# A change to a kernel

A Trainium2 kernel in Tile. Each change is traced through the code before it is run; then its result is given, and at the end why.

## The inputs

From the reference program:

~~~python
D_MODEL = 1024
BATCH = 1
SEQ = 256
DEPTH = 1
DEC_BATCH = 1
DEC_SEQ = 2048
PAST_LEN = 128
GLA_HEADS = 4
GLA_WIDTH = D_MODEL // 2
GLA_DV = GLA_WIDTH // GLA_HEADS
GLA_DK = GLA_DV // 2
GLA_KWIDTH = GLA_HEADS * GLA_DK
GLA_GATE_RANK = 16
GLA_GATE_TAU = 16.0
GLA_CHUNK = 64
SGU_HEADS = 4
SGU_WIDTH = D_MODEL // 4
SGU_HEAD_DIM = SGU_WIDTH // SGU_HEADS
SGU_CHUNK = 128
POOL_WINDOWS = (2, 4, 8, 16)
POOL_GROUPS = len(POOL_WINDOWS)
POOL_WIDTH = D_MODEL // 4
POOL_GROUP_DIM = POOL_WIDTH // POOL_GROUPS
MIX_WIDTH = GLA_WIDTH + SGU_WIDTH + POOL_WIDTH
D_FF = ((8 * D_MODEL // 3 + 127) // 128) * 128
EPS = 1e-6
IN_PARTS = (GLA_KWIDTH, GLA_KWIDTH, GLA_WIDTH, GLA_WIDTH, 2 * GLA_GATE_RANK,
            SGU_WIDTH, SGU_WIDTH, POOL_WIDTH)
IN_WIDTH = sum(IN_PARTS)
IN_SPLITS = tuple(int(s) for s in np.cumsum(IN_PARTS)[:-1])
kernel_name = "hybrid_gla_sgu_pool_encoder"
_first_inputs = setup_inputs
_narrow_inputs = setup_inputs
~~~

The reference program's inputs, by name, type and shape:

~~~text
x_prompt: float32 [1, 256, 1024]
x_sample: float32 [1, 2048, 1024]
norm1_g: float32 [1, 1024]
w_in: float32 [1, 1024, 2336]
gla_gate_w2: float32 [1, 2, 16, 256]
gla_gate_b: float32 [1, 2, 256]
gla_norm_g: float32 [1, 512]
sgu_ln_g: float32 [1, 256]
sgu_ln_b: float32 [1, 256]
sgu_w: float32 [1, 4, 128, 128]
sgu_b: float32 [1, 4, 128]
pool_w: float32 [1, 4, 64, 64]
pool_scale: float32 [1, 256]
w_o: float32 [1, 1024, 1024]
norm2_g: float32 [1, 1024]
w_ffn_in: float32 [1, 1024, 5632]
conv_w: float32 [1, 3, 2816]
conv_b: float32 [1, 2816]
w_ffn_out: float32 [1, 2816, 1024]
norm_f: float32 [1024]
~~~

## The kernel

This version passes the check below.

~~~python
import heapq
from contextlib import ExitStack
import numpy as np
import concourse.bass as bass
import concourse.tile as tile
from concourse import mybir
from concourse._compat import with_exitstack
F32 = mybir.dt.float32
F32R = mybir.dt.float32r
U8 = mybir.dt.uint8
AF = mybir.ActivationFunctionType
ALU = mybir.AluOpType
PSUM = bass.MemoryType.PSUM
DRAM = bass.MemoryType.DRAM
P = 128
D = 1024
KD = D // P
S_SAMPLE = 2048
S_PROMPT = 256
T = S_SAMPLE + S_PROMPT
NT = T // P
DFF = 2816
NJ = DFF // P
EPS = 1e-6
W1C = 1312
W2C = 1024
NRAW = 4
G1 = (0, 512, 896, 1312)
PARTS = (5, 5, 4, 4, 4)
CW = 388
C_ID = 0
C_TF = 128
C_TB = 256
C_MF = 384
C_MB = 512
C_CI = 640
C_IW = 642
C_EL = 644
C_ER = 660
C_N = 676
V_G1 = 0
V_SO = 8
V_G2 = 16
V_NF = 24
V_SB = 32
V_CW = 36
V_CB = V_CW + 3 * NJ
V_N = V_CB + NJ
BLOCKS = [
    [[(0, S_SAMPLE, 1280, 384)], [(0, S_SAMPLE, 1664, 384)]],
    [[(0, S_SAMPLE, 512, 384)], [(0, S_SAMPLE, 896, 384)]],
    [[(0, S_SAMPLE, 0, 384)], [(0, S_SAMPLE, 384, 128), (S_SAMPLE, S_PROMPT, 0, 256)]],
]
SUPERS = [(12, 4), (8, 4), (16, 2), (4, 4), (0, 4)]
class Pipe:
    def __init__(self):
        self.pos, self.n, self.heap = 0, 0, []
    def add(self, gen, delay=0):
        self.n += 1
        heapq.heappush(self.heap, (self.pos + delay, self.n, gen))
    def step(self):
        at, n, gen = heapq.heappop(self.heap)
        try:
            d = next(gen)
        except StopIteration:
            return
        heapq.heappush(self.heap, (max(at, self.pos) + d, n, gen))
    def tick(self):
        self.pos += 1
        while self.heap and self.heap[0][0] <= self.pos:
            self.step()
    def flush(self):
        while self.heap:
            self.step()
@with_exitstack
def trunk(ctx: ExitStack, tc: tile.TileContext, xT, wa, wb, gw2, gb, rows, wsT, plw, wo, w1, w2, vec, cst, yT):
    nc = tc.nc
    V, SC, GP, TE, SY = nc.vector, nc.scalar, nc.gpsimd, nc.tensor, nc.sync
    const = ctx.enter_context(tc.tile_pool(name="const", bufs=1))
    rawp = ctx.enter_context(tc.tile_pool(name="rawp", bufs=NRAW, side="right"))
    psp = ctx.enter_context(tc.tile_pool(name="psp", bufs=1, space=PSUM))
    dr = ctx.enter_context(tc.tile_pool(name="dr", bufs=1, space=DRAM))
    ctx.enter_context(tc.manual_schedule(engines={mybir.EngineType.PE}))
    def ps(name):
        return psp.tile([P, 512], F32, tag="ps", name=name, bufs=5)
    def pmt(name):
        return psp.tile([P, 512], F32, tag="pm", name=name, bufs=3)
    def rawt(name):
        return rawp.tile([P, 1024], F32, tag="raw", name=name)
    d_q = [dr.tile([P, 512], F32, name=f"dq{i}") for i in range(NT)]
    d_o = [dr.tile([P, 512], F32, name=f"do{i}") for i in range(NT)]
    d_e = [dr.tile([P, 512], F32, name=f"de{i}") for i in range(NT)]
    d_c = [dr.tile([P, 2, 2, P], F32, name=f"dc{i}") for i in range(NT)]
    d_w = [dr.tile([P, KD, P], F32, name=f"dw{c}") for c in range(KD)]
    d_x = {s: dr.tile([P, KD, n * P], F32, name=f"dx{s}") for s, n in SUPERS}
    cs = const.tile([P, C_N], F32, name="cs")
    vc = const.tile([P, V_N], F32, name="vc")
    ident = cs[:, C_ID:C_ID + P]
    tri = const.tile([P, 2, P], F32R, name="tri")
    msk = const.tile([P, 2, P], U8, name="msk")
    ones = const.tile([P, P], F32, name="ones")
    V.memset(ones, 1.0)
    mhalf = const.tile([P, 8], F32, name="mhalf")
    V.memset(mhalf, -0.5)
    rr = const.tile([P, NT], F32, name="rr")
    rh = const.tile([P, NT], F32, name="rh")
    cc = const.tile([P, NT, 4], F32, name="cc")
    def split(hi, lo, src, scale=None):
        if scale is None:
            SC.activation(hi, src, AF.Copy)
            V.tensor_tensor(out=lo, in0=src, in1=hi.bitcast(F32), op=ALU.subtract)
        else:
            SC.activation(hi, src, AF.Copy, scale=scale)
            V.scalar_tensor_tensor(out=lo, in0=src, scalar=scale, in1=hi.bitcast(F32),
                                   op0=ALU.mult, op1=ALU.subtract)
    def mm3(out, lh, ll, rhs_h, rhs_l, first, last):
        TE.matmul(out, lh, rhs_h, start=first, stop=False)
        TE.matmul(out, lh, rhs_l, start=False, stop=False)
        TE.matmul(out, ll, rhs_h, start=False, stop=last)
    h4 = lambda t_: t_.rearrange("p (h d) -> p h d", h=4)
    v4 = lambda t_: t_.rearrange("p (h e d) -> p h e d", h=4, e=2)
    pipe = Pipe()
    SC.preload_act_table_set("natural_log_exp_and_others")
    pre = {}
    def pool(name, bufs, side=None):
        return tc.alloc_tile_pool(name=name, bufs=bufs, side=side, reuse_waits="tile")
    xpool = pool("xpool", 2)
    if True:
        w1p = pool("s1w", 1)
        wp = w1p
        s1p = pool("s1", 2, "right")
        sp = s1p
        wh = [wp.tile([P, 2, W1C], F32R, name=f"wk{k}") for k in range(KD)]
        XW = 16 + P
        PAD = 8
        xs, post = {}, {}
        def load1(i):
            xt = xpool.tile([P, KD, P], F32, tag="xt", name="xt")
            SY.dma_start(out=xt, in_=xT[i])
            xs[i] = [xt]
        def prep1(i):
            xt = xs[i][0]
            xh = xpool.tile([P, KD, P], F32R, tag="xh", name="xh")
            xl = xpool.tile([P, KD, P], F32R, tag="xl", name="xl")
            split(xh, xl, xt)
            sq = sp.tile([P, KD, P], F32, tag="sq", name="sq", bufs=1)
            SC.activation(sq, xt, AF.Square)
            GP.tensor_tensor(out=sq[:, 0:4], in0=sq[:, 0:4], in1=sq[:, 4:8], op=ALU.add)
            GP.tensor_tensor(out=sq[:, 0:2], in0=sq[:, 0:2], in1=sq[:, 2:4], op=ALU.add)
            GP.tensor_tensor(out=sq[:, 0], in0=sq[:, 0], in1=sq[:, 1], op=ALU.add)
            xs[i] = (xh, xl, sq)
        load1(0)
        SY.dma_start(out=cs, in_=cst)
        SY.dma_start(out=vc, in_=vec)
        HW1 = W1C // 2
        for k in range(KD):
            for a in range(2):
                raw = rawt("rawa")
                SY.dma_start(out=raw[:, 0:HW1], in_=wa[k][:, a * HW1:(a + 1) * HW1])
                split(wh[k][:, 0, a * HW1:(a + 1) * HW1], wh[k][:, 1, a * HW1:(a + 1) * HW1], raw[:, 0:HW1],
                      vc[:, V_G1 + k:V_G1 + k + 1])
            if k == 0:
                prep1(0)
        load1(1)
        V.tensor_copy(tri[:, 0, :], cs[:, C_TF:C_TF + P])
        V.tensor_copy(tri[:, 1, :], cs[:, C_TB:C_TB + P])
        V.tensor_copy(msk[:, 0, :], cs[:, C_MF:C_MF + P])
        V.tensor_copy(msk[:, 1, :], cs[:, C_MB:C_MB + P])
        zr = rawt("zr")[0:98]
        for r in range(3):
            SY.dma_start(out=zr[32 * r:32 * r + 32, 0:512], in_=gw2)
        SY.dma_start(out=zr[96:98, 0:512], in_=gb)
        zw = sp.tile([98, 512], F32R, name="zw", bufs=1)
        SC.activation(zw, zr[:, 0:512], AF.Copy)
        V.tensor_tensor(out=zw[32:64], in0=zr[32:64, 0:512], in1=zw[32:64].bitcast(F32), op=ALU.subtract)
        zl = sp.tile([98, 512], F32R, tag="qd", name="zl")
        V.tensor_tensor(out=zl[96:98], in0=zr[96:98, 0:512], in1=zw[96:98].bitcast(F32), op=ALU.subtract)
        SY.dma_start(out=zw[97:98].bitcast(F32), in_=zl[97:98].bitcast(F32))
        pw = sp.tile([P, 2, P], F32, name="pw", bufs=1)
        SY.dma_start(out=pw, in_=plw)
        NZ = 2
        af = [sp.tile([P, 512], F32, name=f"af{i}", bufs=1) for i in range(NZ)]
        ab = [sp.tile([P, 512], F32, name=f"ab{i}", bufs=1) for i in range(NZ)]
        for t_ in af + ab:
            GP.memset(t_, 0.0)
        lrs = [sp.tile([98, P], F32R, name=f"lrs{i}", bufs=1) for i in range(NZ)]
        for t_ in lrs:
            GP.memset(t_[96:98].bitcast(F32), 1.0)
        def stat1(i):
            pss = ps("pss")
            TE.matmul(pss[:, 0:1], xs[i][2][:, 0], ones[:, 0:1], start=True, stop=True)
            ms = sp.tile([P, 1], F32, tag="ms", name="ms")
            V.tensor_scalar(out=ms, in0=pss[:, 0:1], scalar1=1.0 / D, scalar2=EPS, op0=ALU.mult, op1=ALU.add)
            GP.tensor_tensor(out=rr[:, i:i + 1], in0=ms, in1=mhalf[:, 0:1], op=ALU.pow)
            GP.tensor_scalar(out=rh[:, i:i + 1], in0=rr[:, i:i + 1], scalar1=0.5, scalar2=None, op0=ALU.mult)
        def main1(i):
            xh, xl, _ = xs[i]
            p1 = sp.tile([P, W1C], F32, tag="p1", name="p1")
            pm = [pmt(f"pm{g}") for g in range(3)]
            def mm(k, g):
                c0, c1 = G1[g], G1[g + 1]
                mm3(pm[g][:, 0:c1 - c0], xh[:, k], xl[:, k], wh[k][:, 0, c0:c1], wh[k][:, 1, c0:c1], k == 0, k == KD - 1)
                pipe.tick()
            def evac(g):
                c0, c1 = G1[g], G1[g + 1]
                SC.activation(p1[:, c0:c1], pm[g][:, 0:c1 - c0], AF.Copy, scale=rr[:, i:i + 1])
            if i in (0, NT - 1):
                for k in range(KD):
                    for g in (2, 0, 1):
                        mm(k, g)
                    if k == 4:
                        stat1(i)
                for g in (2, 0, 1):
                    evac(g)
                pipe.add(post1(i, p1), 2)
            else:
                for g in (2, 0, 1):
                    for k in range(KD):
                        mm(k, g)
                        if g == 2 and k == 2:
                            stat1(i)
                    evac(g)
                    if g == 2:
                        pipe.add(post1(i, p1), 3)
            return p1
        state = {}
        def post1(i, p1):
            first_of = i in (0, 16)
            last_of = i in (15, 17)
            qv = p1[:, 0:256].rearrange("p (h e d) -> p h e d", h=4, e=1)
            kv = p1[:, 256:512].rearrange("p (h e d) -> p h e d", h=4, e=1)
            vv = p1[:, 512:1024].rearrange("p (h d) -> p h d", h=4)
            lr3 = sp.tile([P, 3, 32], F32, tag="lr3", name="lr3", bufs=1)
            V.tensor_copy(lr3, p1[:, 1024:1056].rearrange("p (e r) -> p e r", e=1).to_broadcast([P, 3, 32]))
            pt = ps("plr")
            TE.transpose(pt[0:96, 0:P], lr3.rearrange("p e r -> p (e r)"), ident)
            for b in range(2):
                TE.transpose(pt[:, (b + 1) * P:(b + 2) * P], p1[:, 1056 + b * P:1056 + (b + 1) * P], ident)
            ls = lrs[i % NZ]
            SC.activation(ls[0:96], pt[0:96, 0:P], AF.Copy)
            V.tensor_tensor(out=ls[64:96], in0=pt[64:96, 0:P], in1=ls[64:96].bitcast(F32), op=ALU.subtract)
            xp = sp.tile([P, 2, 2 * PAD + P], F32, tag="xp", name="xp", bufs=3)
            SC.activation(xp[:, :, PAD:PAD + P], pt[:, P:3 * P].rearrange("p (b t) -> p b t", b=2), AF.Copy)
            yield 4
            pz = ps("pz")
            TE.matmul(pz, ls, zw, start=True, stop=True)
            e1 = sp.tile([P, 512], F32, tag="e1", name="e1", bufs=1)
            SC.activation(e1, pz, AF.Abs)
            SC.activation(e1, e1, AF.Exp, scale=-1.0)
            SC.activation(e1, e1, AF.Ln, bias=1.0)
            la = sp.tile([P, 512], F32, tag="la", name="la", bufs=1)
            V.scalar_tensor_tensor(out=la, in0=pz, scalar=0.0, in1=e1, op0=ALU.min, op1=ALU.subtract)
            lah = sp.tile([P, 512], F32R, tag="lah", name="lah", bufs=1)
            lal = sp.tile([P, 512], F32R, tag="lal", name="lal", bufs=1)
            split(lah, lal, la)
            if first_of:
                GP.memset(xp[:, :, 0:PAD], 0.0)
            else:
                pv_ = state["xp"]
                GP.tensor_copy(xp[:, :, 0:PAD], pv_[:, :, P:P + PAD])
                GP.tensor_copy(pv_[:, :, PAD + P:2 * PAD + P], xp[:, :, PAD:2 * PAD])
                pool_tile(i - 1, pv_, i - 1 in (0, 16), False)
            state["xp"] = xp
            if last_of:
                GP.memset(xp[:, :, PAD + P:2 * PAD + P], 0.0)
                pool_tile(i, xp, False, True)
            yield 9
            pg = ps("pg")
            pgv = v4(pg)
            for e in range(2):
                for n, lx in enumerate((lah, lal)):
                    TE.matmul(pgv[:, :, e], tri[:, e], v4(lx)[:, :, e], start=(n == 0), stop=(n == 1),
                              skip_group_check=True)
            pd = ps("pd")
            for h in range(4):
                TE.matmul(pd[:, 2 * h:2 * h + 2], la[:, h * P:(h + 1) * P], cs[:, C_CI:C_CI + 2], start=True, stop=True)
            qd = sp.tile([P, 512], F32, tag="qd", name="qd")
            kd = sp.tile([P, 512], F32, tag="kd", name="kd")
            SC.activation(qd, pg, AF.Exp)
            SC.activation(kd, pg, AF.Exp, scale=-1.0)
            ee = sp.tile([P, 4, 2], F32, tag="ee", name="ee")
            SC.activation(ee, pd[:, 0:8].rearrange("p (h c) -> p h c", h=4), AF.Exp)
            for e in range(2):
                V.scalar_tensor_tensor(out=v4(qd)[:, :, e], in0=qv[:, :, 0], scalar=0.125, in1=v4(qd)[:, :, e],
                                       op0=ALU.mult, op1=ALU.mult)
            V.tensor_tensor(out=v4(kd), in0=kv.to_broadcast([P, 4, 2, 64]), in1=v4(kd), op=ALU.mult)
            if not first_of:
                V.tensor_tensor(out=cc[:, i - 1], in0=state["ee"][:, :, 1], in1=ee[:, :, 0], op=ALU.mult)
            state["ee"] = ee
            yield 6
            ptq, ptk = ps("ptq"), ps("ptk")
            for h in range(4):
                TE.transpose(ptq[:, h * P:(h + 1) * P], qd[:, h * P:(h + 1) * P], ident)
            for h in range(4):
                TE.transpose(ptk[:, h * P:(h + 1) * P], kd[:, h * P:(h + 1) * P], ident)
            qT = sp.tile([P, 512], F32, tag="qT", name="qT")
            kT = sp.tile([P, 512], F32, tag="kT", name="kT", bufs=1)
            SC.activation(qT, ptq, AF.Copy)
            V.tensor_copy(kT, ptk)
            GP.dma_start(out=d_q[i], in_=qT)
            pu = ps("pu")
            for h in range(4):
                TE.matmul(pu[:, h * P:(h + 1) * P], kd[:, h * P:(h + 1) * P], vv[:, h], start=True, stop=True)
            nx = None
            if not last_of:
                nx = sp.tile([P, 512], F32, tag="sx", name="sx")
            if first_of:
                SC.activation(nx[0:64], pu[0:64], AF.Copy)
            else:
                sx = state["sx"]
                SC.activation(sx[64:128], pu[64:128], AF.Copy)
                V.tensor_tensor(out=h4(sx), in0=h4(sx), in1=cc[:, i - 1].rearrange("p (h e) -> p h e", e=1).to_broadcast([P, 4, P]),
                                op=ALU.mult)
                GP.dma_start(out=d_e[i - 1], in_=sx)
                if nx is not None:
                    V.tensor_tensor(out=nx[0:64], in0=pu[0:64], in1=sx[0:64], op=ALU.add)
            state["sx"] = nx
            yield 4
            a0, a1 = af[i % NZ], ab[i % NZ]
            for e, at in ((0, a0), (1, a1)):
                pa = ps(f"pa{e}")
                for h in range(4):
                    TE.matmul(pa[:, h * P:(h + 1) * P], kT[64 * e:64 * e + 64, h * P:(h + 1) * P],
                              qT[64 * e:64 * e + 64, h * P:(h + 1) * P], start=True, stop=True)
                V.copy_predicated(h4(at), msk[:, e:e + 1].to_broadcast([P, 4, P]), h4(pa))
            at = sp.tile([P, 512], F32, tag="at", name="at", bufs=1)
            V.tensor_tensor(out=at, in0=a0, in1=a1, op=ALU.add)
            yield 6
            po = ps("po")
            for h in range(4):
                TE.matmul(po[:, h * P:(h + 1) * P], at[:, h * P:(h + 1) * P], vv[:, h], start=True, stop=True)
            os_ = sp.tile([P, 512], F32, tag="os", name="os", bufs=1)
            SC.activation(os_, po, AF.Copy)
            GP.dma_start(out=d_o[i], in_=os_)
        def pool_tile(i, xp, first, last):
            W = 2 * PAD + P
            s2 = sp.tile([P, 2, W], F32, tag="s2", name="s2", bufs=1)
            s4 = sp.tile([P, 2, W], F32, tag="s4", name="s4", bufs=1)
            s8 = sp.tile([P, W], F32, tag="s8", name="s8", bufs=1)
            s16 = sp.tile([P, W], F32, tag="s16", name="s16", bufs=1)
            V.tensor_tensor(out=s2[:, :, 1:W], in0=xp[:, :, 0:W - 1], in1=xp[:, :, 1:W], op=ALU.add)
            V.tensor_tensor(out=s4[:, :, 2:W - 1], in0=s2[:, :, 1:W - 2], in1=s2[:, :, 3:W], op=ALU.add)
            V.tensor_tensor(out=s8[:, 4:W - 3], in0=s4[:, 1, 2:W - 5], in1=s4[:, 1, 6:W - 1], op=ALU.add)
            V.tensor_tensor(out=s16[:, PAD:PAD + P], in0=s8[:, 4:4 + P], in1=s8[:, 12:12 + P], op=ALU.add)
            dd = sp.tile([P, 2, P], F32, tag="dd", name="dd", bufs=1)
            for (r0, b, sw) in ((0, 0, s2[:, 0]), (64, 0, s4[:, 0]), (0, 1, s8), (64, 1, s16)):
                r = slice(r0, r0 + 64)
                if first:
                    V.tensor_tensor(out=sw[r, PAD:PAD + 8], in0=sw[r, PAD:PAD + 8],
                                    in1=cs[r, C_EL + 8 * b:C_EL + 8 * b + 8], op=ALU.mult)
                if last:
                    V.tensor_tensor(out=sw[r, PAD + P - 8:PAD + P], in0=sw[r, PAD + P - 8:PAD + P],
                                    in1=cs[r, C_ER + 8 * b:C_ER + 8 * b + 8], op=ALU.mult)
                V.scalar_tensor_tensor(out=dd[r, b], in0=sw[r, PAD:PAD + P], scalar=cs[r, C_IW + b:C_IW + b + 1],
                                       in1=xp[r, b, PAD:PAD + P], op0=ALU.mult, op1=ALU.subtract)
            co = sp.tile([P, 2, 2, P], F32R, tag="co", name="co", bufs=1)
            split(co[:, 0], co[:, 1], dd)
            GP.dma_start(out=d_c[i], in_=co.bitcast(F32))
        def wo_prep(c):
            raw = rawt("rawo")
            rv = raw.rearrange("p (k n) -> p k n", k=KD)
            SY.dma_start(out=rv, in_=wo[c])
            yield 8
            V.tensor_tensor(out=rv, in0=rv, in1=vc[:, V_SO:V_SO + KD].rearrange("p (k e) -> p k e", e=1).to_broadcast([P, KD, P]),
                            op=ALU.mult)
            yield 8
            pf = ps("pf")
            for b in range(2):
                TE.matmul(pf[:, b * P:(b + 1) * P], pw[:, b], rv[:, 6 + b], start=True, stop=True)
            SC.activation(raw[:, 6 * P:8 * P], pf[:, 0:2 * P], AF.Copy)
            GP.dma_start(out=d_w[c], in_=rv)
        for i in range(NT):
            if i + 2 < NT:
                load1(i + 2)
            if i + 1 < NT:
                prep1(i + 1)
            if 2 <= i < 2 + KD:
                pipe.add(wo_prep(i - 2), 1)
            if i >= 12 and len(pre) < NRAW:
                k = len(pre)
                pre[k] = rawt("rawb")
                SY.dma_start(out=pre[k], in_=wb[k])
            main1(i)
        w1p.release()
    if True:
        w2p = pool("s2w", 1)
        wp = w2p
        s2p = pool("s2", 2)
        sp2 = s2p
        wh = [wp.tile([P, 2, W2C], F32R, name=f"vk{k}") for k in range(KD)]
        ws = wp.tile([P, 4, P], F32, name="ws")
        rw = wp.tile([P, 512], F32, name="rw")
        xs, ld = {}, {}
        ready = pipe.pos + 34
        def hold(d):
            return max(d, ready - pipe.pos)
        def load2(i):
            xt = xpool.tile([P, KD, P], F32, tag="xt", name="xt2")
            SY.dma_start(out=xt, in_=xT[i])
            first_of, last_of = i in (0, 16), i in (15, 17)
            sl = sp2.tile([P, 512], F32, tag="sl", name="sl", bufs=3)
            if last_of:
                GP.memset(sl[64:128], 0.0)
            else:
                SY.dma_start(out=sl[64:128], in_=d_e[i][64:128])
            if first_of:
                GP.memset(sl[0:64], 0.0)
            else:
                SY.dma_start(out=sl[0:64], in_=d_e[i - 1][0:64])
            qT = sp2.tile([P, 512], F32, tag="qT", name="qT2")
            SY.dma_start(out=qT, in_=d_q[i])
            oi = sp2.tile([P, 512], F32, tag="oi", name="oi")
            SY.dma_start(out=oi, in_=d_o[i])
            xh = xpool.tile([P, KD, P], F32R, tag="xh", name="xh2")
            xl = xpool.tile([P, KD, P], F32R, tag="xl", name="xl2")
            split(xh, xl, xt)
            if not last_of:
                pv_ = ld[i + 1][0]
                for h in range(4):
                    V.scalar_tensor_tensor(out=sl[64:128, h * P:(h + 1) * P], in0=pv_[64:128, h * P:(h + 1) * P],
                                           scalar=cc[64:128, i, h:h + 1], in1=sl[64:128, h * P:(h + 1) * P],
                                           op0=ALU.mult, op1=ALU.add)
            xs[i] = (xh, xl)
            ld[i] = (sl, qT, oi)
        def gla2(i, box):
            sl, qT, oi = ld[i]
            po = ps("po2")
            for h in range(4):
                TE.matmul(po[:, h * P:(h + 1) * P], qT[:, h * P:(h + 1) * P], sl[:, h * P:(h + 1) * P], start=True, stop=True)
            V.tensor_tensor(out=oi, in0=po, in1=oi, op=ALU.add)
            sq = sp2.tile([P, 512], F32, tag="sq", name="sq2", bufs=1)
            SC.activation(sq, oi, AF.Square)
            so = sp2.tile([P, 4], F32, tag="so", name="so")
            V.tensor_reduce(out=so, in_=h4(sq), axis=mybir.AxisListType.X, op=ALU.add)
            V.tensor_scalar(out=so, in0=so, scalar1=1.0 / P, scalar2=EPS, op0=ALU.mult, op1=ALU.add)
            GP.tensor_tensor(out=so, in0=so, in1=mhalf[:, 0:4], op=ALU.pow)
            V.tensor_scalar(out=so, in0=so, scalar1=rh[:, i:i + 1], scalar2=None, op0=ALU.mult)
            box["so"] = so
            return
            yield 0
        def sgu2(i, pm, get, t0):
            uv = sp2.tile([P, 512], F32, tag="uv", name="uv")
            SC.activation(uv, pm, AF.Gelu_apprx_tanh, scale=rr[:, i:i + 1])
            bs = sp2.tile([P, 8], F32, tag="bs", name="bs")
            V.bn_stats(out=bs[:, 0:6], in_=uv[:, 256:512])
            mv = sp2.tile([P, 2], F32, tag="mv", name="mv")
            V.bn_aggr(out=mv, in_=bs[:, 0:6])
            V.tensor_scalar(out=mv[:, 1:2], in0=mv[:, 1:2], scalar1=EPS, scalar2=None, op0=ALU.add)
            GP.tensor_tensor(out=mv[:, 1:2], in0=mv[:, 1:2], in1=mhalf[:, 0:1], op=ALU.pow)
            vn = sp2.tile([P, 256], F32, tag="vn", name="vn")
            V.tensor_scalar(out=vn, in0=uv[:, 256:512], scalar1=mv[:, 0:1], scalar2=mv[:, 1:2],
                            op0=ALU.subtract, op1=ALU.mult)
            V.tensor_tensor(out=vn, in0=vn, in1=rw[:, 0:256], op=ALU.mult)
            V.tensor_tensor(out=vn, in0=vn, in1=rw[:, 256:512], op=ALU.add)
            yield 8
            pb = ps("pb")
            for h in range(4):
                TE.matmul(pb[:, h * 64:(h + 1) * 64], ws[:, h], vn[:, h * 64:(h + 1) * 64], start=True, stop=True)
            for h in range(4):
                V.scalar_tensor_tensor(out=uv[:, h * 64:(h + 1) * 64], in0=pb[:, h * 64:(h + 1) * 64],
                                       scalar=vc[:, V_SB + h:V_SB + h + 1], in1=uv[:, h * 64:(h + 1) * 64],
                                       op0=ALU.add, op1=ALU.mult)
            yield hold(4)
            mh, ml = get()
            pt = ps("ptu")
            for b in range(2):
                TE.transpose(pt[:, b * P:(b + 1) * P], uv[:, b * P:(b + 1) * P], ident)
            split(mh[:, 4:6, t0:t0 + P], ml[:, 4:6, t0:t0 + P], pt[:, 0:256].rearrange("p (b t) -> p b t", t=P))
        def gate2(i, pm, box, get, t0):
            oi, so = ld[i][2], box["so"]
            th = sp2.tile([P, 512], F32, tag="th", name="th")
            SC.activation(th, pm, AF.Tanh, scale=rh[:, i:i + 1])
            V.scalar_tensor_tensor(out=th, in0=th, scalar=1.0, in1=pm, op0=ALU.add, op1=ALU.mult)
            for h in range(4):
                V.scalar_tensor_tensor(out=th[:, h * P:(h + 1) * P], in0=oi[:, h * P:(h + 1) * P],
                                       scalar=so[:, h:h + 1], in1=th[:, h * P:(h + 1) * P], op0=ALU.mult, op1=ALU.mult)
            yield hold(6)
            mh, ml = get()
            pt = ps("ptg")
            for b in range(4):
                TE.transpose(pt[:, b * P:(b + 1) * P], th[:, b * P:(b + 1) * P], ident)
            split(mh[:, 0:4, t0:t0 + P], ml[:, 0:4, t0:t0 + P], pt.rearrange("p (b t) -> p b t", t=P))
        def pool2(i, get, t0):
            mh, ml = get()
            SY.dma_start(out=mh[:, 6:8, t0:t0 + P].bitcast(F32), in_=d_c[i][:, 0])
            SY.dma_start(out=ml[:, 6:8, t0:t0 + P].bitcast(F32), in_=d_c[i][:, 1])
            return
            yield
        def main2(i, n, get, t0):
            pipe.add(pool2(i, get, t0), hold(6))
            xh, xl = xs[i]
            box = {}
            pipe.add(gla2(i, box), 2)
            pm = [pmt(f"qm{g}") for g in range(2)]
            def mm(k, g):
                mm3(pm[g], xh[:, k], xl[:, k], wh[k][:, 0, g * 512:(g + 1) * 512], wh[k][:, 1, g * 512:(g + 1) * 512],
                    k == 0, k == KD - 1)
                pipe.tick()
            if n == 0:
                for k in range(KD):
                    for g in (1, 0):
                        mm(k, g)
                pipe.add(sgu2(i, pm[1], get, t0))
            else:
                for k in range(KD):
                    mm(k, 1)
                pipe.add(sgu2(i, pm[1], get, t0))
                for k in range(KD):
                    mm(k, 0)
            pipe.add(gate2(i, pm[0], box, get, t0))
        def wo_load(c):
            raw = rawt("rawp")
            rv = raw.rearrange("p (k n) -> p k n", k=KD)
            SY.dma_start(out=rv, in_=d_w[c])
            oh = box2["o"].tile([P, KD, P], F32R, tag="oh", name="oh")
            ol = box2["o"].tile([P, KD, P], F32R, tag="ol", name="ol")
            split(oh, ol, rv)
            return oh, ol
        def xr_load(s, m, c):
            xr = box2["o"].tile([P, 4, P], F32, tag="xr", name="xr")
            SY.dma_start(out=xr[:, 0:m], in_=xT[s:s + m, :, c].rearrange("i p t -> p i t"))
            return xr
        def out2(s, m, get, between=None):
            mh, ml = get()
            n = m * P
            nxt = wo_load(0), xr_load(s, m, 0)
            for c in range(KD):
                (oh, ol), xr = nxt
                if c + 1 < KD:
                    nxt = wo_load(c + 1), xr_load(s, m, c + 1)
                pw_ = pmt("pw")
                for k in range(KD):
                    mm3(pw_[:, 0:n], oh[:, k], ol[:, k], mh[:, k, 0:n], ml[:, k, 0:n], k == 0, k == KD - 1)
                    if between is not None:
                        pipe.tick()
                xf = xr.rearrange("p a t -> p (a t)")[:, 0:n]
                V.tensor_tensor(out=xf, in0=pw_[:, 0:n], in1=xf, op=ALU.add)
                GP.dma_start(out=d_x[s][:, c], in_=xf)
        box2 = {}
        def getter(s):
            def get():
                if "o" not in box2:
                    s1p.release()
                    box2["o"] = pool("s2o", 2, "right")
                if s not in box2:
                    box2[s] = tuple(box2["o"].tile([P, KD, 512], F32R, tag=f"m{a}", name=f"m{a}", bufs=1) for a in "hl")
                return box2[s]
            return get
        seq = [(s, m, i) for s, m in SUPERS for i in reversed(range(s, s + m))]
        load2(seq[0][2])
        for k in range(KD):
            if k not in pre:
                pre[k] = rawt("rawb")
                SY.dma_start(out=pre[k], in_=wb[k])
            split(wh[k][:, 0], wh[k][:, 1], pre[k], vc[:, V_G1 + k:V_G1 + k + 1])
        SY.dma_start(out=ws, in_=wsT)
        SY.dma_start(out=rw, in_=rows.partition_broadcast(P))
        due = None
        for n, (s, m, i) in enumerate(seq):
            if i == s + m - 1:
                get = getter(s)
            if n + 1 < len(seq):
                load2(seq[n + 1][2])
            main2(i, n, get, (i - s) * P)
            if due is not None:
                out2(*due)
                due = None
            if i == s:
                due = (s, m, get)
        pipe.flush()
        s2p.release()
        w2p.release()
        xpool.release()
    if True:
        xp_ = pool("fx", 1)
        spf = pool("fs", 2)
        wp_ = pool("fw", 1)
        def rsq(x2, off, n):
            acc = None
            for k in range(KD):
                s = spf.tile([P, CW], F32, tag="tm", name="nsq")
                SC.activation(s[:, 0:n], x2[:, k, off:off + n], AF.Square)
                if acc is None:
                    acc = s
                    s = spf.tile([P, CW], F32, tag="nac", name="nac", bufs=1)
                    first = acc
                    acc = s
                elif first is not None:
                    GP.tensor_tensor(out=acc[:, 0:n], in0=first[:, 0:n], in1=s[:, 0:n], op=ALU.add)
                    first = None
                else:
                    GP.tensor_tensor(out=acc[:, 0:n], in0=acc[:, 0:n], in1=s[:, 0:n], op=ALU.add)
            yield 20
            starts = list(range(0, n - P + 1, P))
            if n % P:
                starts.append(n - P)
            pn = ps("pn")
            nb = len(starts)
            for b, c0 in enumerate(starts):
                TE.matmul(pn[:, b:b + 1], acc[:, c0:c0 + P], ones[:, 0:1], start=True, stop=True)
            r = spf.tile([P, 4], F32, tag="rt", name="rt")
            V.tensor_scalar(out=r[:, 0:nb], in0=pn[:, 0:nb], scalar1=1.0 / D, scalar2=EPS, op0=ALU.mult, op1=ALU.add)
            GP.tensor_tensor(out=r[:, 0:nb], in0=r[:, 0:nb], in1=mhalf[:, 0:nb], op=ALU.pow)
            dg = spf.tile([P, CW], F32, tag="dg", name="dg", bufs=1)
            for b, c0 in enumerate(starts):
                w = min(P, n - b * P)
                V.tensor_scalar(out=dg[:, b * P:b * P + w], in0=ident[:, P - w:P], scalar1=r[:, b:b + 1], scalar2=None, op0=ALU.mult)
            yield 8
            pr = ps("pr")
            TE.matmul(pr[:, 0:n], ones, dg[:, 0:n], start=True, stop=True)
            return pr
        def load_chunk(segs, slot):
            x2 = xp_.tile([P, KD, CW], F32, tag=f"x2{slot}", name="x2", bufs=1)
            col, outs = 0, []
            for (base, S, s0, n) in segs:
                lo, hi = s0 - 1, s0 + n + 1
                if lo < 0:
                    GP.memset(x2[:, :, col:col + 1], 0.0)
                if hi > S:
                    GP.memset(x2[:, :, col + n + 1:col + n + 2], 0.0)
                for s, m in SUPERS:
                    a, e = max(lo, s * P - base, 0), min(hi, (s + m) * P - base, S)
                    if a < e:
                        o = base - s * P
                        SY.dma_start(out=x2[:, :, col + a - lo:col + e - lo], in_=d_x[s][:, :, o + a:o + e])
                outs.append((col + 1, n, base + s0))
                col += n + 2
            return x2, col, outs
        def norm_chunk(x2, ni, slot, res):
            pr = yield from rsq(x2, 0, ni)
            hh = xp_.tile([P, KD, CW], F32R, tag=f"hh{slot}", name="hh", bufs=1)
            hl = xp_.tile([P, KD, CW], F32R, tag=f"hl{slot}", name="hl", bufs=1)
            for k in range(KD):
                tm = spf.tile([P, CW], F32, tag="tm", name="tm")
                V.scalar_tensor_tensor(out=tm[:, 0:ni], in0=x2[:, k, 0:ni], scalar=vc[:, V_G2 + k:V_G2 + k + 1],
                                       in1=pr[:, 0:ni], op0=ALU.mult, op1=ALU.mult)
                split(hh[:, k, 0:ni], hl[:, k, 0:ni], tm[:, 0:ni])
            res.append((hh, hl, ni))
        fw = {}
        def prep1_(j):
            out = []
            for e in range(2):
                raw = rawt("rawf")
                rv = raw.rearrange("p (k n) -> p k n", k=KD)
                SY.dma_start(out=rv, in_=w1[j][:, e])
                fh = wp_.tile([P, KD, P], F32R, tag="fh", name="fh", bufs=3)
                fl = wp_.tile([P, KD, P], F32R, tag="fl", name="fl", bufs=3)
                split(fh, fl, rv)
                out.append((fh, fl))
            fw[j] = out
        def ffn1(j, hs, us):
            (ah, al), (gh, gl) = fw.pop(j)
            out = []
            for (hh, hl, ni) in hs:
                no = ni - 2
                pa = pmt("fa")
                for k in range(KD):
                    mm3(pa[:, 0:ni], ah[:, k], al[:, k], hh[:, k, 0:ni], hl[:, k, 0:ni], k == 0, k == KD - 1)
                    pipe.tick()
                pu = ps("fu")
                for k in range(KD):
                    mm3(pu[:, 0:no], gh[:, k], gl[:, k], hh[:, k, 1:1 + no], hl[:, k, 1:1 + no], k == 0, k == KD - 1)
                    pipe.tick()
                t0 = spf.tile([P, CW], F32, tag="t0", name="t0")
                cw = lambda e: vc[:, V_CW + e * NJ + j:V_CW + e * NJ + j + 1]
                SC.activation(t0[:, 0:no], pa[:, 1:1 + no], AF.Identity, scale=cw(1), bias=vc[:, V_CB + j:V_CB + j + 1])
                V.scalar_tensor_tensor(out=t0[:, 0:no], in0=pa[:, 0:no], scalar=cw(0), in1=t0[:, 0:no], op0=ALU.mult, op1=ALU.add)
                V.scalar_tensor_tensor(out=t0[:, 0:no], in0=pa[:, 2:2 + no], scalar=cw(2), in1=t0[:, 0:no], op0=ALU.mult, op1=ALU.add)
                SC.activation(t0[:, 0:no], t0[:, 0:no], AF.Silu)
                V.tensor_tensor(out=t0[:, 0:no], in0=t0[:, 0:no], in1=pu[:, 0:no], op=ALU.mult)
                uh = up_.tile([P, CW - 2], F32R, tag="uh", name="uh", bufs=2 * PARTS[0] + 2)
                ul = up_.tile([P, CW - 2], F32R, tag="ul", name="ul", bufs=2 * PARTS[0] + 2)
                split(uh[:, 0:no], ul[:, 0:no], t0[:, 0:no])
                out.append((uh, ul))
            us[j] = out
        gw = {}
        def prep2(j0, n, c):
            raw = rawt("rawg")
            rv = raw.rearrange("p (k n) -> p k n", k=KD)[:, 0:n]
            SY.dma_start(out=rv, in_=w2[c][:, j0:j0 + n])
            gh = up_.tile([P, PARTS[0], P], F32R, tag="gh", name="gh", bufs=2)
            gl = up_.tile([P, PARTS[0], P], F32R, tag="gl", name="gl", bufs=2)
            split(gh[:, 0:n], gl[:, 0:n], rv)
            gw[j0, c] = gh, gl
        def ffn2(j0, n, c, xs, us):
            gh, gl = gw.pop((j0, c))
            for q, (x2, ni, outs) in xs:
                no = ni - 2
                py = pmt("py")
                for k in range(n):
                    uh, ul = us[j0 + k][q]
                    mm3(py[:, 0:no], gh[:, k], gl[:, k], uh[:, 0:no], ul[:, 0:no], k == 0, k == n - 1)
                    pipe.tick()
                V.tensor_tensor(out=x2[:, c, 1:1 + no], in0=py[:, 0:no], in1=x2[:, c, 1:1 + no], op=ALU.add)
        def finish(x2, ni, outs):
            no = ni - 2
            pr = yield from rsq(x2, 1, no)
            for k in range(KD):
                V.scalar_tensor_tensor(out=x2[:, k, 1:1 + no], in0=x2[:, k, 1:1 + no], scalar=vc[:, V_NF + k:V_NF + k + 1],
                                       in1=pr[:, 0:no], op0=ALU.mult, op1=ALU.mult)
                if k % 4 == 3:
                    for (col, n, t) in outs:
                        SY.dma_start(out=yT[:, k - 3:k + 1, t:t + n], in_=x2[:, k - 3:k + 1, col:col + n])
        starts = [sum(PARTS[:q]) for q in range(len(PARTS))]
        xs = [load_chunk(segs, q) for q, segs in enumerate(BLOCKS[0])]
        hs = []
        for q, (x2, ni, outs) in enumerate(xs):
            pipe.add(norm_chunk(x2, ni, q, hs), 24 if q == 0 else 28)
        prep1_(0)
        out2(*due, between=pipe)
        pipe.flush()
        box2["o"].release()
        up_ = pool("fu", 1)
        for bi, blk in enumerate(BLOCKS):
            final = bi == len(BLOCKS) - 1
            us = {}
            todo = list(range(NJ))
            for q, n in enumerate(PARTS):
                j0 = starts[q]
                lastq = q == len(PARTS) - 1
                while todo and todo[0] < min(j0 + n + 1, NJ):
                    j = todo.pop(0)
                    if j + 1 < NJ:
                        prep1_(j + 1)
                    elif not final:
                        prep1_(0)
                    ffn1(j, hs, us)
                    if j == 10 and not final:
                        nxs = [load_chunk(segs, 2 * ((bi + 1) % 2) + q_) for q_, segs in enumerate(BLOCKS[bi + 1])]
                if lastq and not final:
                    nhs = []
                    for q_, (x2, ni, outs) in enumerate(nxs):
                        pipe.add(norm_chunk(x2, ni, q_, nhs), 1 + 4 * q_)
                xe = list(enumerate(xs))
                jobs = [(c, xe) for c in range(KD)]
                if lastq and final:
                    jobs = [(c, [e]) for e in xe for c in range(KD)]
                prep2(j0, n, jobs[0][0])
                for t_, (c, sel) in enumerate(jobs):
                    if t_ + 1 < len(jobs):
                        prep2(j0, n, jobs[t_ + 1][0])
                    ffn2(j0, n, c, sel, us)
                    if lastq and final and c == KD - 1:
                        pipe.add(finish(*sel[0][1]))
            if final:
                pipe.flush()
            else:
                for q_, a in enumerate(xs):
                    pipe.add(finish(*a), 30 + 40 * q_)
                xs, hs = nxs, nhs
        for p_ in (up_, wp_, spf, xp_):
            p_.release()
def _consts():
    c = np.zeros((P, C_N), np.float32)
    t = np.arange(P)
    c[:, C_ID:C_ID + P] = np.eye(P)
    s, i = t[:, None], t[None, :]
    c[:, C_TF:C_TF + P] = (1.0 * ((i >= 64) & (s >= 64) & (s <= i)) - 1.0 * ((i < 64) & (s > i) & (s < 64))) / 16.0
    c[:, C_TB:C_TB + P] = (1.0 * ((i < 64) & (s >= i) & (s < 64)) - 1.0 * ((i >= 64) & (s >= 64) & (s < i))) / 16.0
    c[:, C_MF:C_MF + P] = s <= i
    c[:, C_MB:C_MB + P] = s >= i
    c[:, C_CI:C_CI + 2] = (t[:, None] // 64 == np.arange(2)[None]) / 16.0
    win = np.array([[2, 8], [4, 16]])
    for half in range(2):
        rows = slice(64 * half, 64 * half + 64)
        for b in range(2):
            w = int(win[half, b])
            h = w // 2
            c[rows, C_IW + b] = 1.0 / w
            for u in range(8):
                left = min(u, h) + h
                right = h + min(h, 8 - u)
                c[rows, C_EL + 8 * b + u] = w / left
                c[rows, C_ER + 8 * b + u] = w / right
    return c
def kernel(**inputs):
    import concourse.bacc as _bacc
    from concourse.bass_utils import run_bass_kernel_spmd as _run
    f = np.float32
    g = {k: np.asarray(v) for k, v in inputs.items()}
    x = np.concatenate([g["x_sample"].reshape(S_SAMPLE, D), g["x_prompt"].reshape(S_PROMPT, D)], 0)
    xT = np.ascontiguousarray(x.reshape(NT, P, KD, P).transpose(0, 3, 2, 1))
    w = g["w_in"][0]
    wa = np.ascontiguousarray(np.concatenate([w[:, 0:1024], w[:, 1536:1568], w[:, 2080:2336]], 1).reshape(KD, P, W1C))
    wb = np.ascontiguousarray(np.concatenate([w[:, 1024:1536], w[:, 1568:2080]], 1).reshape(KD, P, W2C))
    gw2 = np.zeros((2, 16, 4, 2, 64), f)
    gb = np.zeros((2, 4, 2, 64), f)
    for e in range(2):
        gw2[e, :, :, e, :] = g["gla_gate_w2"][0, e].reshape(16, 4, 64)
        gb[0, :, e] = g["gla_gate_b"][0, e].reshape(4, 64)
        gb[1, :, e] = g["gla_gate_b"][0, e].reshape(4, 64)
    gw2 = gw2.reshape(32, 512)
    gb = gb.reshape(2, 512)
    rows = np.concatenate([g["sgu_ln_g"][0], g["sgu_ln_b"][0]])
    wsT = np.ascontiguousarray(g["sgu_w"][0].transpose(2, 0, 1))
    plw = np.zeros((2, 64, 2, 2, 64), f)
    for q in range(4):
        plw[q % 2, :, q // 2, q % 2, :] = g["pool_w"][0, q].T
    plw = plw.reshape(P, 2, P)
    wo = np.ascontiguousarray(g["w_o"][0].reshape(KD, P, KD, P).transpose(2, 1, 0, 3))
    w1 = np.ascontiguousarray(g["w_ffn_in"][0].reshape(KD, P, 2, NJ, P).transpose(3, 1, 2, 0, 4))
    w2 = np.ascontiguousarray(g["w_ffn_out"][0].reshape(NJ, P, KD, P).transpose(2, 1, 0, 3))
    so = np.concatenate([g["gla_norm_g"][0], np.ones(256, f), g["pool_scale"][0]])
    cols = [g["norm1_g"][0].reshape(KD, P).T, so.reshape(KD, P).T, g["norm2_g"][0].reshape(KD, P).T,
            g["norm_f"].reshape(KD, P).T, g["sgu_b"][0].T]
    cols += [g["conv_w"][0, e].reshape(NJ, P).T for e in range(3)] + [g["conv_b"][0].reshape(NJ, P).T]
    vec = np.ascontiguousarray(np.concatenate(cols, 1))
    arrays = dict(xT=xT, wa=wa, wb=wb, gw2=gw2, gb=gb, rows=rows, wsT=wsT, plw=plw, wo=wo, w1=w1, w2=w2, vec=vec,
                  cst=_consts())
    nc = _bacc.Bacc("TRN2", target_bir_lowering=False, num_devices=1)
    args = [nc.dram_tensor(f"in_{n}", a.shape, mybir.dt.from_np(a.dtype), kind="ExternalInput").ap() for n, a in arrays.items()]
    y = nc.dram_tensor("out_y", (P, KD, T), F32, kind="ExternalOutput").ap()
    with tile.TileContext(nc) as tc:
        trunk(tc, *args, y)
    r = _run(nc, [{f"in_{n}": a for n, a in arrays.items()}], core_ids=[0])
    yt = np.asarray(r.results[0]["out_y"]).transpose(2, 1, 0).reshape(T, D)
    ys = np.ascontiguousarray(yt[:S_SAMPLE]).reshape(1, S_SAMPLE, D)
    yp = np.ascontiguousarray(yt[S_SAMPLE:]).reshape(1, S_PROMPT, D)
    return yp, ys
~~~

## The check

Each version is built for the chip and then run in the instruction-level simulator with its race detector on. The run must end, and the outputs must be finite and agree with the reference within bounds. A version can fail by a data race, a semaphore race, a deadlock, NaN or inf, wrong values, a read of memory that it has not written, or a refusal by the build. The simulator fills memory that was never written with NaN and refuses most reads of bytes that still belong to an earlier tile. Tile gives a tile its slot at its first write; tiles of one tag take their slots in the order in which the code first writes them, while other ready work may be reordered; a deadlock over slots is found when the kernel is built.

## Change 1, to the kernel above

~~~diff
--- before.py
+++ after.py
@@ -150,7 +150,6 @@
             GP.tensor_tensor(out=sq[:, 0], in0=sq[:, 0], in1=sq[:, 1], op=ALU.add)
             xs[i] = (xh, xl, sq)
         load1(0)
-        SY.dma_start(out=cs, in_=cst)
         SY.dma_start(out=vc, in_=vec)
         HW1 = W1C // 2
         for k in range(KD):
@@ -161,7 +160,10 @@
                       vc[:, V_G1 + k:V_G1 + k + 1])
             if k == 0:
                 prep1(0)
-        load1(1)
+                load1(1)
+            if k == 1:
+                prep1(1)
+        SY.dma_start(out=cs, in_=cst)
         V.tensor_copy(tri[:, 0, :], cs[:, C_TF:C_TF + P])
         V.tensor_copy(tri[:, 1, :], cs[:, C_TB:C_TB + P])
         V.tensor_copy(msk[:, 0, :], cs[:, C_MF:C_MF + P])
@@ -193,36 +195,39 @@
             V.tensor_scalar(out=ms, in0=pss[:, 0:1], scalar1=1.0 / D, scalar2=EPS, op0=ALU.mult, op1=ALU.add)
             GP.tensor_tensor(out=rr[:, i:i + 1], in0=ms, in1=mhalf[:, 0:1], op=ALU.pow)
             GP.tensor_scalar(out=rh[:, i:i + 1], in0=rr[:, i:i + 1], scalar1=0.5, scalar2=None, op0=ALU.mult)
-        def main1(i):
-            xh, xl, _ = xs[i]
-            p1 = sp.tile([P, W1C], F32, tag="p1", name="p1")
-            pm = [pmt(f"pm{g}") for g in range(3)]
-            def mm(k, g):
+        def evac1(i, p1, pm, g):
+            c0, c1 = G1[g], G1[g + 1]
+            SC.activation(p1[:, c0:c1], pm[g][:, 0:c1 - c0], AF.Copy, scale=rr[:, i:i + 1])
+        def main1(tiles):
+            p1 = {i: sp.tile([P, W1C], F32, tag="p1", name="p1") for i in tiles}
+            pm = {i: [(ps if n else pmt)(f"pm{g}") for g in range(3)] for n, i in enumerate(tiles)}
+            def mm(i, k, g):
+                xh, xl, _ = xs[i]
                 c0, c1 = G1[g], G1[g + 1]
-                mm3(pm[g][:, 0:c1 - c0], xh[:, k], xl[:, k], wh[k][:, 0, c0:c1], wh[k][:, 1, c0:c1], k == 0, k == KD - 1)
+                mm3(pm[i][g][:, 0:c1 - c0], xh[:, k], xl[:, k], wh[k][:, 0, c0:c1], wh[k][:, 1, c0:c1], k == 0, k == KD - 1)
                 pipe.tick()
-            def evac(g):
-                c0, c1 = G1[g], G1[g + 1]
-                SC.activation(p1[:, c0:c1], pm[g][:, 0:c1 - c0], AF.Copy, scale=rr[:, i:i + 1])
-            if i in (0, NT - 1):
+            if tiles[0] in (0, NT - 1):
                 for k in range(KD):
+                    for i in tiles:
+                        for g in (2, 0, 1):
+                            mm(i, k, g)
+                    if k == 4:
+                        for i in tiles:
+                            stat1(i)
+                for n, i in enumerate(tiles):
                     for g in (2, 0, 1):
-                        mm(k, g)
-                    if k == 4:
-                        stat1(i)
-                for g in (2, 0, 1):
-                    evac(g)
-                pipe.add(post1(i, p1), 2)
+                        evac1(i, p1[i], pm[i], g)
+                    pipe.add(post1(i, p1[i]), 2 + 16 * n)
             else:
+                i, = tiles
                 for g in (2, 0, 1):
                     for k in range(KD):
-                        mm(k, g)
+                        mm(i, k, g)
                         if g == 2 and k == 2:
                             stat1(i)
-                    evac(g)
+                    evac1(i, p1[i], pm[i], g)
                     if g == 2:
-                        pipe.add(post1(i, p1), 3)
-            return p1
+                        pipe.add(post1(i, p1[i]), 3)
         state = {}
         def post1(i, p1):
             first_of = i in (0, 16)
@@ -372,7 +377,7 @@
         for i in range(NT):
             if i + 2 < NT:
                 load1(i + 2)
-            if i + 1 < NT:
+            if 1 <= i < NT - 1:
                 prep1(i + 1)
             if 2 <= i < 2 + KD:
                 pipe.add(wo_prep(i - 2), 1)
@@ -380,7 +385,10 @@
                 k = len(pre)
                 pre[k] = rawt("rawb")
                 SY.dma_start(out=pre[k], in_=wb[k])
-            main1(i)
+            if i == 0:
+                main1([0, 1])
+            elif i > 1:
+                main1([i])
         w1p.release()
     if True:
         w2p = pool("s2w", 1)
@@ -575,22 +583,22 @@
         xp_ = pool("fx", 1)
         spf = pool("fs", 2)
         wp_ = pool("fw", 1)
-        def rsq(x2, off, n):
+        def rsq(x2, off, n, eng, wait):
             acc = None
             for k in range(KD):
                 s = spf.tile([P, CW], F32, tag="tm", name="nsq")
                 SC.activation(s[:, 0:n], x2[:, k, off:off + n], AF.Square)
                 if acc is None:
                     acc = s
-                    s = spf.tile([P, CW], F32, tag="nac", name="nac", bufs=1)
+                    s = spf.tile([P, CW], F32, tag="nac", name="nac", bufs=2)
                     first = acc
                     acc = s
                 elif first is not None:
-                    GP.tensor_tensor(out=acc[:, 0:n], in0=first[:, 0:n], in1=s[:, 0:n], op=ALU.add)
+                    eng.tensor_tensor(out=acc[:, 0:n], in0=first[:, 0:n], in1=s[:, 0:n], op=ALU.add)
                     first = None
                 else:
-                    GP.tensor_tensor(out=acc[:, 0:n], in0=acc[:, 0:n], in1=s[:, 0:n], op=ALU.add)
-            yield 20
+                    eng.tensor_tensor(out=acc[:, 0:n], in0=acc[:, 0:n], in1=s[:, 0:n], op=ALU.add)
+            yield wait
             starts = list(range(0, n - P + 1, P))
             if n % P:
                 starts.append(n - P)
@@ -626,8 +634,8 @@
                 outs.append((col + 1, n, base + s0))
                 col += n + 2
             return x2, col, outs
-        def norm_chunk(x2, ni, slot, res):
-            pr = yield from rsq(x2, 0, ni)
+        def norm_chunk(x2, ni, slot, res, eng, wait):
+            pr = yield from rsq(x2, 0, ni, eng, wait)
             hh = xp_.tile([P, KD, CW], F32R, tag=f"hh{slot}", name="hh", bufs=1)
             hl = xp_.tile([P, KD, CW], F32R, tag=f"hl{slot}", name="hl", bufs=1)
             for k in range(KD):
@@ -692,9 +700,9 @@
                     mm3(py[:, 0:no], gh[:, k], gl[:, k], uh[:, 0:no], ul[:, 0:no], k == 0, k == n - 1)
                     pipe.tick()
                 V.tensor_tensor(out=x2[:, c, 1:1 + no], in0=py[:, 0:no], in1=x2[:, c, 1:1 + no], op=ALU.add)
-        def finish(x2, ni, outs):
+        def finish(x2, ni, outs, wait=24):
             no = ni - 2
-            pr = yield from rsq(x2, 1, no)
+            pr = yield from rsq(x2, 1, no, V, wait)
             for k in range(KD):
                 V.scalar_tensor_tensor(out=x2[:, k, 1:1 + no], in0=x2[:, k, 1:1 + no], scalar=vc[:, V_NF + k:V_NF + k + 1],
                                        in1=pr[:, 0:no], op0=ALU.mult, op1=ALU.mult)
@@ -705,7 +713,7 @@
         xs = [load_chunk(segs, q) for q, segs in enumerate(BLOCKS[0])]
         hs = []
         for q, (x2, ni, outs) in enumerate(xs):
-            pipe.add(norm_chunk(x2, ni, q, hs), 24 if q == 0 else 28)
+            pipe.add(norm_chunk(x2, ni, q, hs, V if q else GP, 34 + 6 * q), 1)
         prep1_(0)
         out2(*due, between=pipe)
         pipe.flush()
@@ -725,23 +733,23 @@
                     elif not final:
                         prep1_(0)
                     ffn1(j, hs, us)
-                    if j == 10 and not final:
+                    if j == NJ - 3 and not final:
+                        nhs = []
+                        for q_, (x2, ni, outs) in enumerate(nxs):
+                            pipe.add(norm_chunk(x2, ni, q_, nhs, V if q_ else GP, 64 + 8 * q_), 1)
+                    if j == 8 and not final:
                         nxs = [load_chunk(segs, 2 * ((bi + 1) % 2) + q_) for q_, segs in enumerate(BLOCKS[bi + 1])]
-                if lastq and not final:
-                    nhs = []
-                    for q_, (x2, ni, outs) in enumerate(nxs):
-                        pipe.add(norm_chunk(x2, ni, q_, nhs), 1 + 4 * q_)
                 xe = list(enumerate(xs))
                 jobs = [(c, xe) for c in range(KD)]
                 if lastq and final:
-                    jobs = [(c, [e]) for e in xe for c in range(KD)]
+                    jobs = [(c, xe) for c in range(2)] + [(c, [e]) for e in xe for c in range(2, KD)]
                 prep2(j0, n, jobs[0][0])
                 for t_, (c, sel) in enumerate(jobs):
                     if t_ + 1 < len(jobs):
                         prep2(j0, n, jobs[t_ + 1][0])
                     ffn2(j0, n, c, sel, us)
                     if lastq and final and c == KD - 1:
-                        pipe.add(finish(*sel[0][1]))
+                        pipe.add(finish(*sel[0][1], wait=10))
             if final:
                 pipe.flush()
             else:
~~~

### Trace

1. Hunks in order.
- The load of `cs` moves after the weight loop. `load1(1)` and `prep1(1)` move into it (tags `xt`, `xh`, `xl`, `sq`).
- `main1` takes a list. The second tile of the pair takes its three accumulators from tag `ps` (5 banks) rather than `pm` (3 banks). `post1` of the pair gets delays `2 + 16 * n`.
- The driver loop skips `prep1(1)` at i = 0, runs `main1([0, 1])`, skips i = 1, then runs single tiles.
- `rsq` gains `eng` and `wait`, and `nac` goes to bufs=2. `norm_chunk` and `finish` pass them on, with new delays.
- The next chunk's load moves to j == 8 and its norm to j == NJ - 3. The final jobs share c = 0, 1 between both chunks.

2. Is `cs` read before its new load? Inside the weight loop only `vc[:, V_G1 + k...]` is read, and `prep1` reads only `xs[i][0]`. The first readers, `tri` and `msk`, follow the DMA. That closes.

3. Can the early `prep1(1)` block on `sq` (bufs=1)? Its Square needs the release of sq(0), which is read by `stat1(0)` at k == 4. That matmul follows matmuls needing wh[0..4], whose splits are partly on ScalarE and are written in the code after the Square. ScalarE is not in `manual_schedule(engines={PE})`, so the ready splits may be placed ahead of the blocked Square. On TensorE, `stat1(0)` precedes `stat1(1)`, so sq(0) is released before sq(1) is needed. No cycle is forced here.

4. Do the banks suffice in `main1([0, 1])`? Tile 0 takes 3 `pm`, tile 1 takes 3 `ps`, and two `pss` make 5 `ps` in all. The pipe is empty, since `wo_prep` starts at i = 2. The widths 512, 384 and 416 fp32 each fit a 512-column bank, the limit the Trainium skill's PSUM page gives for one matmul output. This fits exactly.

5. Pipe positions. `mm` ticks once per (tile, k, g): 2 * 8 * 3 = 48, so pos = 48 at the end of the pair. `post1(0)` is added for 50 and `post1(1)` for 48 + 18 = 66. The yields of `post1` are 4, 9, 6, 4, 6. Hence `post1(0)` runs its stages at 50, 54, 63, 69, 73 and 79. The stage at 79 issues `TE.matmul(po..., at..., vv[:, h])`, and `vv` is a view of p1(0). `post1(1)` runs at 66, 70, 79, 85, 89, 95.

6. Tile 2 next. `main1([2])` runs g = 2 over ticks 49 to 56, then `evac1(2, ..., 2)` at pos 56, then `pipe.add(post1(2, ...), 3)` for 59. Which slot does p1(2) get? `p1` is made by `sp.tile([P, W1C], F32, tag="p1", name="p1")` with no bufs argument, from `s1p = pool("s1", 2, "right")`, so there are two slots. p1(0) and p1(1) hold both. p1(2) is first written by that evacuation and needs p1(0) or p1(1) released. The last readers of those tiles are the po matmuls at 79 and 95.

7. Is anything on TensorE before 79 dependent on that evacuation? At 59, `post1(2)` runs
`V.tensor_copy(lr3, p1[:, 1024:1056]...)` and then `TE.transpose(pt[0:96, 0:P], lr3...)`. The copy reads p1(2) as written by `evac1` of g = 2, the range 896:1312. TensorE order is manual, so the transpose at 59 stands ahead of the po matmul at 79. The circle is: transpose(2) at 59 waits for the `lr3` copy; the copy waits for evac(2); evac(2) waits for a p1 slot; the slot waits for po(0) at 79; po(0) stands behind transpose(2) on TensorE.

8. Could freedom on the other engines break it? The evacuation is on ScalarE and the copy on VectorE, but neither has its input sooner under any order. Both edges are data or slot edges, and the remaining edge is the fixed order of TensorE. A second circle confirms it: `main1([3])` writes a fourth `pm` tile from pos 72, and all three `pm` banks are then held by tile 2, whose evacuations all write p1(2). That is also before 79.

9. Does the arithmetic agree with the passing code? There, tile 0 ends at pos 24 and `post1(0)` is added for 26, so its po stage is at 26 + 29 = 55. The first write of p1(2) comes at 24 + 24 + 8 = 56. The old margin was one tick. For a steady tile whose main part starts at pos b, `post1` starts at b + 11 and po comes at b + 40, while p1 of the tile two later is written at b + 56. The count matches the two slots. In the new version the order is 56 against 79.

10. A further place is the order of `post1` generators through `state`. The second stage of `post1(2)` is at 63, while that of `post1(1)` is at 70. So `pv_ = state["xp"]` in tile 2 takes tile 0's xp and calls `pool_tile(1, pv_, ...)` with it. `state["ee"]` and `state["sx"]` are crossed as well: stage 3 of tile 2 is at 72, that of tile 1 at 79. Those values would be wrong if the kernel ran.

11. The later hunks. VectorE adding fp32 SBUF tiles in `rsq` is legal. `nac` bufs=2 serves the two chunks now in flight together. For `norm_chunk` at j == 19, the first stage is 1 tick on and the second 64 later, while ffn1 of j = 20, 21 takes 2 * 2 * 16 = 64 ticks. So the first rewrite of `hh0` is written after their reads. The shared final jobs still cover every c once for each chunk, and c == KD - 1 is still reached one chunk at a time. Nothing here fails before step 7.

12. Ranking. The slot circle of steps 6 to 8 holds on every schedule, because TensorE order is fixed and only two `p1` slots exist. It is met while the kernel is built. The crossed `state` of step 10 would give wrong values, but only in a kernel that builds. The forecast is a deadlock over the `p1` slots, found at build.

Verdict before the run: it deadlocks (chance of passing: 3 in 100).

### Result

The version deadlocked.

~~~text
DeadlockException: Deadlock detected!
Tile rawo_1499 (needed by I-1500, InstDMACopy from kernel.py::367) is waiting for a slot of tag 'raw' of pool 'rawp' (bufs=4); all of that tag's slots are held by rawo_1075, rawo_1287, rawo_500, rawo_788.
Tile xh_758 (needed by I-760, InstActivation from kernel.py::110) is waiting for a slot of tag 'xh' (without tag= or offset=, a tile's tag is its name) of pool 'xpool' (bufs=2); all of that tag's slots are held by xh_473, xh_484.
Tile sq_762 (needed by I-763, InstActivation from kernel.py::147) is waiting for a slot of tag 'sq' (without tag= or offset=, a tile's tag is its name) of pool 's1' (bufs=1); all of that tag's slots are held by sq_488.
Tile xt_1057 (needed by I-1058, InstDMACopy from kernel.py::139) is waiting for a slot of tag 'xt' (without tag= or offset=, a tile's tag is its name) of pool 'xpool' (bufs=2); all of that tag's slots are held by xt_482, xt_756.
Tile p1_493 (needed by I-552, InstActivation from kernel.py::200) is waiting for a slot of tag 'p1' (without tag= or offset=, a tile's tag is its name) of pool 's1' (bufs=2); all of that tag's slots are held by p1_301, p1_302.
If the tiles on a line above must be live at the same time, raise bufs= for their tag or give some of them another tag.
  line 821, in kernel: with tile.TileContext(nc) as tc:
~~~

## Trying a fix

Steps 6 to 8 hold: `p1_493`, needed by I-552 in `evac1`, is tile 2's; `p1_301` and `p1_302` are the pair's. Its write at 56 gets a third place, outside `s1`, which stage 2 keeps. Step 10's order needs `post1` starts 50, 60, 70, 83.

~~~diff
--- before.py
+++ after.py
@@ -200,5 +200,5 @@
             SC.activation(p1[:, c0:c1], pm[g][:, 0:c1 - c0], AF.Copy, scale=rr[:, i:i + 1])
         def main1(tiles):
-            p1 = {i: sp.tile([P, W1C], F32, tag="p1", name="p1") for i in tiles}
+            p1 = {i: (w1p if n else sp).tile([P, W1C], F32, tag="p1", name="p1") for n, i in enumerate(tiles)}
             pm = {i: [(ps if n else pmt)(f"pm{g}") for g in range(3)] for n, i in enumerate(tiles)}
             def mm(i, k, g):
@@ -218,5 +218,5 @@
                     for g in (2, 0, 1):
                         evac1(i, p1[i], pm[i], g)
-                    pipe.add(post1(i, p1[i]), 2 + 16 * n)
+                    pipe.add(post1(i, p1[i]), 2 + 10 * n)
             else:
                 i, = tiles
@@ -228,5 +228,5 @@
                     evac1(i, p1[i], pm[i], g)
                     if g == 2:
-                        pipe.add(post1(i, p1[i]), 3)
+                        pipe.add(post1(i, p1[i]), 14 if i == 2 else 3)
         state = {}
         def post1(i, p1):
~~~

Tile 2 finds a free slot at 56; tile 3's write at 80 follows po(0) at 79, tile 4's at 104 follows po(2) at 99. Spacings of 10, 10 and 13 keep `state` in order and `la` read before it is rewritten. The 5248 extra bytes per partition lie in `s1w`, gone before stage 2, where about 211000 of about 212800 bytes are taken. The main risk is a fault hidden in the later hunks, whose counts seem sound. Chance of passing: 86 in 100.

The patched version passed the check.

The patched version passed in the simulator, though it was not run on a chip. The patch cures the fault: the pair stays, p1(1) takes its place from `w1p`, and the delays of `post1(1)` and `post1(2)` change. It takes 5248 more bytes per partition in `s1w` and starts `post1(2)` at 70, not 59. "Step 10's order needs `post1` starts 50, 60, 70, 83" is too strong: starts 50, 59, 69 and 83 also keep it. No run tested the later hunks alone.

## Why change 1 failed

A tile gets its slot at its first write, and, when all slots of its tag are held, only once an earlier holder's last access is done; `manual_schedule` fixes TensorE's order, so no reader there can move ahead of a TensorE instruction written before it that depends on the write waiting for the slot. Before the change `po(0)` came at 55 and the first write of p1(2) at 56, so two slots were enough. A later start of `post1(1)` and `post1(2)` alone would not do: with `post1(0)` at 50, its `po` stays at 79, while `main1([3])` needs a `pm` bank from 72, and those banks wait for the evacuations into p1(2).

On a chip. The build stops while the instructions are being ordered, so no program exists and nothing reaches a chip.

The trace in hindsight. The forecast was right, by the real cause. Steps 6 and 7 decided it. Step 3 puts the splits of wh[0..4] in the code after the Square of `prep1(1)`; those of wh[0] and wh[1] stand before it, and only those of wh[2] to wh[4] follow. The result settles the doubt in step 3: the early `prep1(1)` did not block on `sq`. The holder `sq_488` is numbered after `p1_302`, so a `prep1` call made after `main1([0, 1])` had already been given the slot. The crossed `state` of step 10 was not run; the patched version does not have it, since its stages keep tile order. The later hunks of step 11 were not shown sound by the failed build; they ran in the patched version, which passed.

To carry over. When a change shifts the first write or the last reader of a tile in a software pipeline whose TensorE order is manual, recompute the tick of each slot's last reader against the tick at which the next tile of that tag is first written and first needed on TensorE. Check as well that stages sharing a `state` entry still run in tile order.
